# A change to a kernel

A Trainium2 kernel in raw Bass. Each change is traced through the code before it is run; then its result is given, and at the end why.

## The inputs

From the reference program:

~~~python
D_MODEL = 1024
BATCH = 1
SEQ = 256
DEPTH = 2
CHUNK = 64
N_MIXERS = 2
POOL_WINDOWS = (2, 4, 8, 16)
N_POOL_GROUPS = len(POOL_WINDOWS)
POOL_GROUP_DIM = D_MODEL // N_POOL_GROUPS
HEAD_DIM = 64
N_HEADS = D_MODEL // HEAD_DIM
Q_BLOCK = 128
D_FF_DENSE = ((8 * D_MODEL // 3 + 127) // 128) * 128
N_EXPERTS = 8
TOP_K = 2
D_FF_EXPERT = 7 * D_MODEL // 2
RMS_EPS = 1e-6
N_POOL_LAYERS = (DEPTH + 1) // 2
N_ATTN_LAYERS = DEPTH // 2
N_DENSE_LAYERS = (DEPTH + 1) // 2
N_MOE_LAYERS = DEPTH // 2
NEG_INF = -1e30
kernel_name = "hybrid_pool_fox_moe_trunk"
_drawn_inputs = setup_inputs
def setup_inputs(seed: int = 0) -> dict:
    key = jax.random.key(seed)
    ks = jax.random.split(key, 16)
    D, H = D_MODEL, N_HEADS
    def nrm(k, shape, fan_in):
        return jax.random.normal(k, shape, jnp.float32) * (fan_in ** -0.5)
    x = jax.random.normal(ks[0], (BATCH, SEQ, D), jnp.float32)
    norm_g = 1.0 + 0.05 * jax.random.normal(ks[1], (DEPTH, 4, D), jnp.float32)
    pool_w = nrm(ks[2], (N_POOL_LAYERS, N_POOL_GROUPS, POOL_GROUP_DIM, POOL_GROUP_DIM), POOL_GROUP_DIM)
    pool_scale = 1.0 + 0.1 * jax.random.normal(ks[3], (N_POOL_LAYERS, D), jnp.float32)
    attn_w_in = nrm(ks[4], (N_ATTN_LAYERS, D, 3 * D + H), D)
    attn_b_f = 3.0 + 0.5 * jax.random.normal(ks[5], (N_ATTN_LAYERS, H), jnp.float32)
    attn_w_out = nrm(ks[6], (N_ATTN_LAYERS, D, D), D)
    ffn_w_gate = nrm(ks[7], (N_DENSE_LAYERS, D, D_FF_DENSE), D)
    ffn_w_up = nrm(ks[8], (N_DENSE_LAYERS, D, D_FF_DENSE), D)
    ffn_w_down = nrm(ks[9], (N_DENSE_LAYERS, D_FF_DENSE, D), D_FF_DENSE)
    moe_w_router = nrm(ks[10], (N_MOE_LAYERS, D, N_EXPERTS), D)
    moe_w_gate = nrm(ks[11], (N_MOE_LAYERS, N_EXPERTS, D, D_FF_EXPERT), D)
    moe_w_up = nrm(ks[12], (N_MOE_LAYERS, N_EXPERTS, D, D_FF_EXPERT), D)
    moe_w_down = nrm(ks[13], (N_MOE_LAYERS, N_EXPERTS, D_FF_EXPERT, D), D_FF_EXPERT)
    return {"x": x, "norm_g": norm_g, "pool_w": pool_w, "pool_scale": pool_scale,
            "attn_w_in": attn_w_in, "attn_b_f": attn_b_f, "attn_w_out": attn_w_out,
            "ffn_w_gate": ffn_w_gate, "ffn_w_up": ffn_w_up, "ffn_w_down": ffn_w_down,
            "moe_w_router": moe_w_router, "moe_w_gate": moe_w_gate,
            "moe_w_up": moe_w_up, "moe_w_down": moe_w_down}
def setup_inputs(seed=0):
    import zlib
    import numpy as np
    out = dict(_drawn_inputs(seed))
    spreads = {}
    factors = {}
    for name, (base, spread) in spreads.items():
        noise = np.random.default_rng([zlib.crc32(name.encode()), seed]).standard_normal(out[name].shape)
        drawn = base * np.exp(spread * noise) if base else spread * noise
        out[name] = __import__('jax').numpy.asarray(drawn.astype(out[name].dtype))
    for name, factor in factors.items():
        out[name] = (out[name] * factor).astype(out[name].dtype)
    return out
~~~

## The kernel

This version passes the check below. Parts that the changes do not touch are left out, as marked.

~~~python
from contextlib import ExitStack, nullcontext
import numpy as np
import concourse.bass as bass
from concourse import mybir
P = 128
D = 1024
KB = D // P
T = 256
TB = T // P
HALF = 512
POOL_WINDOWS = (2, 4, 8, 16)
POOL_G = len(POOL_WINDOWS)
H = 16
HD = D // H
LO_ROW = 64
# ... lines 16 to 20 left out
E = 8
# ... lines 22 to 25 left out
UNIT = 2048
RAW_SLOTS = 10
EXTRA_SLOTS = 5
# ... lines 29 to 31 left out
QK_U0 = V_U0 + 4
OUT_U0 = QK_U0 + H // 2
# ... lines 34 to 61 left out
        for i, to in enumerate((sel, sel2)):
# ... lines 63 to 89 left out
def trunk(nc, x_d, norm_g, pool_w, pool_scale, w_in, b_f, w_out, ffn_gate, ffn_up, ffn_down,
# ... lines 91 to 97 left out
    AX = mybir.AxisListType
    with ExitStack() as ctx:
        def sb(name, shape, dt=f32):
            return ctx.enter_context(nc.sbuf_tensor(name, shape, dt))
        def sem(name):
            return ctx.enter_context(nc.semaphore(name))
        with nc.sbuf_tensor("order", [P, 8], f32) as order, nc.sbuf_tensor("order_i", [P, 8], u32) as order_i:
            pass
        gain_t = sb("gain_t", [P, KB])
        gain_t0 = sb("gain_t0", [P, KB])
        sums = sb("sums", [P, 8, TB, 2])
        root_t = sb("root_t", [P, 8, TB])
        rstd = sb("rstd", [P, 8, TB])
        gain_t6 = sb("gain_t6", [P, KB])
        bf = sb("bf", [H, 1])
        with nc.sbuf_tensor("raw_lo", [P, RAW_SLOTS, UNIT], f32r) as raw_lo:
            pass
        raw = sb("raw", [P, RAW_SLOTS, UNIT])
        w_hi = sb("w_hi", [P, SPLIT_SLOTS, UNIT], f32r)
        x = sb("x", [P, TB, D])
        xn = sb("xn", [P, TB, D])
# ... lines 119 to 124 stand in the diff
            pass
        with nc.sbuf_tensor("raw_h_lo", [P, UNIT], f32r) as raw_h_lo:
            pass
        with nc.sbuf_tensor("pool_y", [P, TB, D], f32) as pool_y:
            pass
        h_lo = sb("h_lo", [P, KB, T], f32r)
        with nc.sbuf_tensor("o_hi", [P, KB, T], f32r) as o_hi:
            pass
        y = sb("y", [P, TB, D])
        with nc.sbuf_tensor("gain", [P, 2, D], f32) as gain:
            pass
        h_b = sb("h_b", [P, KB, CAP_B])
        aT_b = sb("aT_b", [P, HALF])
        gain_last = sb("gain_last", [P, D])
        consts = sb("consts", [P, C_ALL])
        silu = sb("silu", [P, HALF])
        act = sb("act", [P, HALF])
        with nc.sbuf_tensor("aT_b2", [P, HALF], f32) as aT_b2:
            pass
        aT_hi = sb("aT_hi", [P, HALF], f32r)
        aT_lo = sb("aT_lo", [P, HALF], f32r)
        with nc.sbuf_tensor("small_w", [P, KB, H + E], f32) as small_w:
            pass
        ctab = sb("ctab", [P, 12, E])
        ahead = sb("ahead", [P, E, E])
        prod = sb("prod", [P, TB, 2, E])
        wf2 = sb("wf2", [P, KB, 2 * H], f32r)
        wr_g = sb("wr_g", [P, KB, E])
        with nc.sbuf_tensor("bands", [P, POOL_G, 3 * P], f32) as bands, \
                nc.sbuf_tensor("scale", [P, D], f32) as scale:
            pass
        with ExitStack() as attn:
            def sa(name, shape, dt=f32):
                return attn.enter_context(nc.sbuf_tensor(name, shape, dt))
            with nc.sbuf_tensor("w_hi_q", [P, UNIT], f32r) as w_hi_q:
                pass
            qk = sa("qk", [P, 2 * T])
            logit = sa("logit", [P, 2, 3 * P])
            pT = sa("pT", [P, 2, 3 * P])
            fz = sa("fz", [H, T])
            fe = sa("fe", [H, T])
            fl = sa("fl", [H, T])
            ncT = sa("ncT", [H, T])
            ncT2 = sa("ncT2", [LO_ROW + H, T], f32r)
# ... lines 169 to 172 left out
            with nc.sbuf_tensor("w_hi_h", [P, UNIT], f32r) as w_hi_h:
                pass
            head_row = sa("head_row", [LO_ROW + H, H, P], f32r)
            with nc.sbuf_tensor("silu_w", [P, HALF], f32) as silu_w, nc.sbuf_tensor("act_w", [P, HALF], f32) as act_w, \
                    nc.sbuf_tensor("aT_hi_w", [P, HALF], f32r) as aT_hi_w, \
                    nc.sbuf_tensor("aT_lo_w", [P, HALF], f32r) as aT_lo_w:
                pass
            with nc.sbuf_tensor("h_whole", [P, KB, T], f32) as h_whole:
                pass
            o_lo = sa("o_lo", [P, KB, T], f32r)
            with nc.sbuf_tensor("norm_rows", [KB, P], f32) as norm_rows, nc.sbuf_tensor("ident8", [KB, KB], f32) as ident8:
                pass
            with nc.sbuf_tensor("w_hi_v", [P, UNIT], f32r) as w_hi_v:
                pass
            v = sa("v", [P, TB, D])
            aT_hi_x = sa("aT_hi_x", [P, HALF], f32r)
            aT_lo_x = sa("aT_lo_x", [P, HALF], f32r)
        ye = sb("ye", [P, D])
        sel = sb("sel", [P, TB, P])
        gsel = sb("gsel", [P, TB, P])
        gselT = sb("gselT", [P, T])
# ... lines 194 to 213 left out
        with nc.sbuf_tensor("raw_extra_lo", [P, EXTRA_SLOTS - 1, UNIT], f32r) as raw_extra_lo:
            pass
        raw_extra = sb("raw_extra", [P, EXTRA_SLOTS - 1, UNIT])
        bank = [ctx.enter_context(nc.psum_tensor(f"bank{i}", [P, HALF], f32)) for i in range(8)]
# ... lines 218 to 228 left out
        unit_used = sem("unit_used")
# ... lines 230 to 235 left out
        heads_in = sem("heads_in")
# ... lines 237 to 255 left out
        out_in = sem("out_in")
        sq_done = sem("sq_done")
        dve = sem("dve")
        xn_done = sem("xn_done")
        tr_done = sem("tr_done")
        h_hi_done = sem("h_hi_done")
        h_lo_done = sem("h_lo_done")
        y0_psum = sem("y0_psum")
        y_done = sem("y_done")
        yg_done = sem("yg_done")
        x_done = sem("x_done")
        silu_done = sem("silu_done")
        act_done = sem("act_done")
        aT_psum = sem("aT_psum")
        aT_hi_done = sem("aT_hi_done")
        aT_lo_done = sem("aT_lo_done")
        small_hi = sem("small_hi")
        small_lo = sem("small_lo")
        f_psum = sem("f_psum")
        fz_done = sem("fz_done")
        fe_done = sem("fe_done")
# ... lines 277 to 282 stand in the diff
        mx_done = sem("mx_done")
        exp_done = sem("exp_done")
        p_done = sem("p_done")
        pT_psum = sem("pT_psum")
        pT_done = sem("pT_done")
        o_psum = sem("o_psum")
        o_hi_done = sem("o_hi_done")
        o_lo_done = sem("o_lo_done")
        out_half = sem("out_half")
        x_front = sem("x_front")
        x_t_done = sem("x_t_done")
        lg_psum = sem("lg_psum")
        gap_done = sem("gap_done")
        gexp_done = sem("gexp_done")
        m_done = sem("m_done")
        rank_psum = sem("rank_psum")
        rtab_done = sem("rtab_done")
        pairs_done = sem("pairs_done")
        gates_done = sem("gates_done")
        rank_copied = sem("rank_copied")
        sel_done = sem("sel_done")
# ... lines 304 to 317 left out
        for u in range(MOE_U0):
            on_slot[u % RAW_SLOTS] += 32 if QK_U0 <= u < OUT_U0 else 16
# ... lines 320 to 333 left out
        def raw_slot(s):
            if s == RAW_SLOTS:
                return raw_h[:, :]
            return raw[:, s, :] if s < RAW_SLOTS else raw_extra[:, s - RAW_SLOTS - 1, :]
        def lo_slot(s):
            if s == RAW_SLOTS:
                return raw_h_lo[:, :]
# ... lines 341 to 358 left out
        def hi_place(u):
            if u >= QK_U0:
# ... lines 361 to 384 left out
        def b_cols(s):
            return D if s < N_BG - 1 else HALF
# ... lines 387 to 419 left out
        def bank_blocks(phase, b):
            return bank[input_bank(phase, b)][:, :].rearrange("p (b n) -> p b n", n=T if phase == 0 else P)
        block = ctx.enter_context(nc.Block())
        @block.sync
        def _(sp):
# ... lines 425 to 428 left out
            def load(u, src, n):
                if u >= RAW_SLOTS:
                    sp.wait_ge(unit_used, u - RAW_SLOTS + 1)
# ... lines 432 to 436 left out
            sp.dma_start(scale[:, :], pool_scale.to_broadcast([P, D])).then_inc(scale_in, 16)
            sp.dma_start(gain[:, 1, :], norm_g[0, 1:2, :].to_broadcast([P, D])).then_inc(pool_gain_in, 16)
# ... lines 439 to 443 left out
            sp.dma_start(small_w[:, :, 0:H],
                         w_in[0, :, 3 * D:3 * D + H].rearrange("(k p) n -> p k n", p=P)).then_inc(small_in, 16)
# ... lines 446 to 450 left out
            for s in range(1, N_FS):
# ... lines 452 to 455 left out
                for i in range(units_f(s - 1)):
                    load(u_down(s - 1) + i, rows(ffn_down[0], f_block(s - 1) + 2 * i, 2, 0, D), D)
            for i in range(2):
                load(u_down(LAST_FS) + i, rows(ffn_down[0], f_block(LAST_FS) + 2 * i, 2, 0, D), D)
            for i in range(4):
                load(V_U0 + i, rows(w_in[0], 4 * (i % 2), 4, 2 * D + (i // 2) * HALF, HALF), HALF)
            for j in range(H // 2):
                u = QK_U0 + j
                sp.wait_ge(unit_used, u - RAW_SLOTS + 1)
                for i in range(2):
                    sp.dma_start(part(raw, u % RAW_SLOTS, T)[:, :, i * P:(i + 1) * P],
                                 rows(w_in[0], 0, KB, i * D + j * P, P)).then_inc(raw_in[u % RAW_SLOTS], 16)
            for i in range(4):
                load(OUT_U0 + i, rows(w_out[0], 2 * i, 2, 0, D), D)
            def matrix(w, e):
                return w[0, bass.ds(e, 1), :, :].rearrange("a k n -> (a k) n")
            def raw_free(p, j):
                pair, at = divmod(j, PAIR_UNITS)
                if at < ROUND_UNITS:
                    sp.wait_ge(unit_used, p * ROUND_UNITS + (pair * ROUND_UNITS + MOE_U0 + at + 1))
                else:
                    sp.wait_ge(b_used, p * (2 * ROUND_UNITS) + (pair * 2 * ROUND_UNITS + used_b(0, at)))
            def load_e(p, j, src, n):
# ... lines 479 to 481 left out
                elif EXPERT_RING[j] < RAW_SLOTS:
                    sp.wait_ge(unit_used, MOE_U0 - RAW_SLOTS + EXPERT_RING[j] + 1)
                else:
                    sp.wait_ge(*[(unit_used, OUT_U0), (unit_used, OUT_U0 + 1), (unit_used, MOE_U0), (x_done, 6),
                                 (x_done, 6)][EXPERT_RING[j] - RAW_SLOTS])
                sp.dma_start(blocks_of(raw_slot(s), n), src).then_inc(raw_in[s], 16)
            def expert_a(p, e, ahead=0):
                at = ahead * 2 * ROUND_UNITS
                gate_e, up_e, down_e = matrix(moe_gate, e), matrix(moe_up, e), matrix(moe_down, e)
                for s in range(-1, N_BG):
                    if s < N_BG - 1:
                        n, blocks = b_cols(s + 1), KB // units_b(s + 1)
                        for u in range(units_b(s + 1)):
                            load_e(p, at + j_gate(s + 1) + u, rows(gate_e, blocks * u, blocks, (s + 1) * D, n), n)
                    if s >= 0:
                        for u in range(2):
                            load_e(p, at + j_down(s, 0) + u, row_pairs(down_e, KB * s + 2 * u), UNIT)
                    if s < N_BG - 1:
                        for u in range(units_b(s + 1)):
                            load_e(p, at + j_up(s + 1) + u, rows(up_e, blocks * u, blocks, (s + 1) * D, n), n)
                    if s >= 0 and halves_a(s) == 2:
                        for u in range(2):
                            load_e(p, at + j_down(s, 1) + u, row_pairs(down_e, KB * s + 4 + 2 * u), UNIT)
            def expert_b(p, e):
                gate_e, up_e, down_e = matrix(moe_gate, e), matrix(moe_up, e), matrix(moe_down, e)
                for s in range(-1, N_BG):
                    if s < N_BG - 1:
                        n, blocks = b_cols(s + 1), KB // units_b(s + 1)
                        for u in range(units_b(s + 1)):
                            load_e(p, j_gate_b(s + 1) + u, rows(gate_e, blocks * u, blocks, (s + 1) * D, n), n)
                        for u in range(units_b(s + 1)):
                            load_e(p, j_up_b(s + 1) + u, rows(up_e, blocks * u, blocks, (s + 1) * D, n), n)
                    if s >= 0:
                        for u in range(units_b(s)):
                            load_e(p, j_down_b(s) + u, row_pairs(down_e, KB * s + 2 * u), UNIT)
# ... lines 517 to 532 left out
        def _(sc):
            def split_hi(to, source, arrived, used):
                sc.wait_ge(raw_in[source], arrived)
                if used is not None:
                    sc.wait_ge(unit_used, used)
                nc.scalar.activation(to, raw_slot(source), ACT.Copy).then_inc(hi_ready, 1)
            def hi(u):
# ... lines 540 to 561 left out
            def input_hi(phase, blocks=range(TB)):
                for b in [2 * tb + i for tb in blocks for i in range(2)]:
                    sc.wait_ge(tr_done, 4 * phase + b + 1)
                    nc.scalar.activation(input_part(h_hi, phase, b), bank_blocks(phase, b),
                                         ACT.Copy).then_inc(h_hi_done, 1)
            def gained(k, columns, tb):
                return nc.scalar.activation(h_whole[:, k, tb * P:(tb + 1) * P], columns, ACT.Copy, scale=gain_t[:, k:k + 1])
# ... lines 569 to 573 left out
            def dense_hi(tb):
# ... lines 575 to 578 left out
                nc.scalar.activation(h_hi[:, :, tok], h_whole[:, :, tok], ACT.Copy).then_inc(h_hi_done, 1)
# ... lines 580 to 586 left out
            for half in range(2):
                cols = slice(half * HALF, (half + 1) * HALF)
                nc.scalar.activation(xn[:, 0, cols], x[:, 0, cols], ACT.Copy, scale=rstd[:, 0, 0:1]).then_inc(xn_half, 1)
# ... lines 590 to 593 left out
            for b in (2, 3):
                sc.wait_ge(tr_done, b + 1)
                for i in range(4):
                    k = 4 * (b - 2) + i
                    step = nc.scalar.activation(h_whole[:, k, P:T], bank[b][:, i * P:(i + 1) * P], ACT.Copy,
                                                scale=gain_t0[:, k:k + 1])
# ... lines 600 to 609 left out
            hi(WHOLE_UNITS)
# ... lines 611 to 618 left out
            hi(WHOLE_UNITS + 1)
            sc.wait_ge(small_in, 64)
            nc.scalar.activation(wf2[:, :, 0:H], small_w[:, :, 0:H], ACT.Copy).then_inc(small_hi, 1)
            def silu_dense(s, tb):
                if tb == 0:
                    sc.wait_ge(unit_used, u_gate(s) + units_f(s))
                if s > 0:
                    sc.wait_ge(act_done, at_f(s - 1, tb))
                if s == 0:
                    for t in range(TB):
                        cols = slice(t * FG, (t + 1) * FG)
                        step = nc.scalar.activation(silu[:, cols], bank[4][:, cols], ACT.Silu, scale=rstd[:, 2, t:t + 1])
                    step.then_inc(silu_done, 1)
                else:
                    nc.scalar.activation(silu_d[tb][:, :], bank[tb][:, :], ACT.Silu,
                                         scale=rstd[:, 2, tb:tb + 1]).then_inc(silu_done, 1)
            def aT_high(to, q):
                sc.wait_ge(aT_psum, q)
                nc.scalar.activation(to[:, :], bank[2][:, :], ACT.Copy).then_inc(aT_hi_done, 1)
            def aT_high_dense(s, tb):
# ... lines 639 to 642 left out
                elif s > 0:
                    sc.wait_ge(unit_used, u_down(s - 1) + units_f(s - 1))
                nc.scalar.activation(aT_dense(s, tb)[0][:, :], bank[2 + tb][:, :], ACT.Copy).then_inc(aT_hi_done, 1)
            split_dense = [WHOLE_UNITS + 2]
            def hi_upto(u):
                while split_dense[0] <= u:
                    hi(split_dense[0])
# ... lines 650 to 672 left out
            post_squares(3, 1, ffn_out, (unit_used, V_U0), in_xn, after=5)
            squares(4, 1)
            hi_upto(QK_U0)
            input_hi(2, [1])
            sc.wait_ge(fz_done, 1)
            nc.scalar.activation(fe[:, :], fe[:, :], ACT.Exp, scale=-1.0).then_inc(fe_done, 1)
            sc.wait_ge(fe_done, 1)
            nc.scalar.activation(fl[:, :], fe[:, :], ACT.Ln, bias=1.0).then_inc(fl_done, 1)
            for half in range(2):
                sc.wait_ge(unit_used, V_U0 + half + 3)
                for tb in range(TB):
                    nc.scalar.activation(v[:, tb, half * HALF:(half + 1) * HALF], bank[4 + 2 * tb + half][:, :],
                                         ACT.Copy).then_inc(v_done, 1)
                if half == 0:
                    hi(QK_U0 + 1)
            def pT_copy(j):
                for i in range(2):
                    sc.wait_ge(pT_psum, 2 * j + i + 1)
                    if j > 0:
                        sc.wait_ge(o_psum, j)
                    nc.scalar.activation(pT[:, i, :], bank[4 + i][:, 0:3 * P], ACT.Copy).then_inc(pT_done, 1)
            def out_hi(j):
                sc.wait_ge(o_psum, j + 1)
# ... lines 696 to 705 stand in the diff
                for i in range(2):
                    for b in range(TB):
                        sc.wait_ge(mx_done, 2 * j + i + 1)
                        nc.scalar.activation(logit[:, i, b * P:(2 * b + 1) * P], logit[:, i, b * P:(2 * b + 1) * P],
                                             ACT.Exp, bias=nmx[:, j, 2 * i + b:2 * i + b + 1],
                                             accum_out=den[:, j, 2 * i + b:2 * i + b + 1]).then_inc(exp_done, 1)
            hi(OUT_U0 + 2)
            pT_copy(H // 2 - 1)
            out_hi(H // 2 - 1)
            hi(OUT_U0 + 3)
            def attn_out(tb, half):
                return bank[(3, 7, 1, 2)[2 * tb + half]][:, :]
            hi(MOE_U0)
            sc.wait_ge(eps_done, 1)
            nc.scalar.activation(root_t[:, 6, 1:2], root_t[:, 7, 0:1], ACT.Sqrt).then_inc(sqrt_done, 1)
            post_squares(5, 0, attn_out, (y0_psum, 3), in_xn, after=7)
            for half in range(2):
                sc.wait_ge(*((out_half, 1), (unit_used, MOE_U0))[half])
                nc.scalar.activation(in_xn(1, half), attn_out(1, half), ACT.Square,
                                     accum_out=sums[:, 5, 1, half:half + 1]).then_inc(sq_done, 1)
                if half == 0:
                    sc.wait_ge(sq_done, sq_at(5, 1) - 1)
                    nc.scalar.activation(root_t[:, 6, 0:1], sums[:, 5, 1, 0:1], ACT.Copy, scale=1.0 / D,
# ... lines 729 to 731 left out
            nc.scalar.activation(root_t[:, 5, 0:1], sums[:, 5, 1, 1:2], ACT.Sqrt, scale=1.0 / D,
                                 bias=root_t[:, 6, 0:1]).then_inc(sqrt_done, 1)
            def residual_copied(tb):
                for b in (2 * tb, 2 * tb + 1):
                    sc.wait_ge(tr_done, 4 * 3 + b + 1)
                    nc.scalar.activation(input_part(x_t, 3, b), bank_blocks(3, b), ACT.Copy).then_inc(x_t_done, 1)
# ... lines 738 to 742 left out
            nc.scalar.activation(root_t[:, 5, :], sums[:, 6, :, 0], ACT.Sqrt, scale=1.0 / D,
                                 bias=root_t[:, 7, 0:1]).then_inc(sqrt_done, 1)
            for j in range(1, 3):
                hi(MOE_U0 + j)
            def he_hi(p, ahead=0):
                for i in range(2):
                    sc.wait_ge(he_psum, p * 3 + (3 * ahead + i + 1))
                    nc.scalar.activation(h_e[:, 0, 4 * i:4 * i + 4, :], bank_blocks(3, 6 + i),
                                         ACT.Copy).then_inc(he_hi_done, 1)
# ... lines 752 to 754 left out
            hi(MOE_U0 + 3)
            nc.scalar.activation(root_t[:, 7, 1:2], consts[:, C_ONES:C_ONES + 1], ACT.Silu)
            pairs = [None]
            def pair(p):
# ... lines 759 to 769 left out
                def silu_halves(s):
                    for h in range(halves_a(s)):
                        sc.wait_ge(unit_used, used(last_gate(s)))
                        sc.wait_ge(act_done, q0 + (2 * s - 1 + h if s else 0))
                        nc.scalar.activation(silu_a[h][:, :], bank[gate_bank[h]][:, :], ACT.Silu).then_inc(silu_done, 1)
                def aT_high_a(s, h):
                    if h == 1:
                        sc.wait_ge(unit_used, used(j_down(s, 0) + 1))
                    elif s > 0:
                        sc.wait_ge(unit_used, used(j_down(s - 1, 1) + 1))
# ... lines 780 to 782 left out
                for s in range(N_BG):
                    hi_to(min(before_transpose(s) + 2, ROUND_UNITS - 1))
                    aT_high_a(s, 0)
                    if s == 1:
                        sc.wait_ge(gT_psum, p * 2 + 1)
                        nc.scalar.activation(gselT[:, :], bank[3][:, 0:T], ACT.Copy).then_inc(gT_done, 1)
# ... lines 789 to 794 left out
                nc.scalar.activation(h_b[:, :, :], bank[6][:, :].rearrange("p (k c) -> p k c", c=CAP_B),
                                     ACT.Copy).then_inc(h_b_done, 1)
                sc.wait_ge(unit_used, used(ROUND_UNITS - 1))
                nc.scalar.activation(ye[:, 0:HALF], bank[4][:, :], ACT.Copy).then_inc(ye_act, 1)
                for s in range(N_BG):
# ... lines 800 to 803 left out
                    if s == 0:
                        sc.wait_ge(gT_psum, p * 2 + 2)
                        nc.scalar.activation(gselT[:, :], bank[3][:, 0:T], ACT.Copy).then_inc(gT_done, 1)
# ... lines 807 to 814 left out
                nc.scalar.activation(ye[:, 0:HALF], bank[4][:, :], ACT.Copy).then_inc(ye_act, 1)
# ... lines 816 to 835 left out
        def _(ve):
# ... lines 837 to 845 left out
            def lo(u):
                split_lo(hi_slot(u), slot_of(u), u + 1 - WHOLE_UNITS)
            def lo_half(u, half):
                cols = slice(half * (UNIT // 2), (half + 1) * (UNIT // 2))
# ... lines 850 to 854 left out
            def root(n, first, blocks=1):
# ... lines 856 to 860 left out
                nc.vector.tensor_scalar(m4, total, 0.25 / D, 0.25 * EPS, ALU.mult, ALU.add)
                link(nc.vector.tensor_scalar(m, total, 1.0 / D, EPS, ALU.mult, ALU.add))
# ... lines 863 to 874 left out
                last = nc.vector.scalar_tensor_tensor(rstd[:, n, first:first + blocks], p, -15.0 / 16, r,
# ... lines 876 to 882 left out
            def quick_root(n, first, blocks, sqrt_at, mean=False):
# ... lines 884 to 888 left out
                if mean:
                    nc.vector.tensor_scalar(m, total, 1.0 / D, EPS, ALU.mult, ALU.add).then_inc(mean_done, 1)
                link(nc.vector.tensor_scalar(half_m, total, -0.5 / D, -0.5 * EPS, ALU.mult, ALU.add))
# ... lines 892 to 924 left out
            def input_lo(phase, blocks=range(TB)):
                for b in [2 * tb + i for tb in blocks for i in range(2)]:
                    ve.wait_ge(h_hi_done, h_at(phase, b))
                    nc.vector.tensor_tensor(input_part(h_lo, phase, b), bank_blocks(phase, b),
                                            input_part(h_hi, phase, b).bitcast(f32),
# ... lines 930 to 932 left out
            def add_halves(tb):
                for half in range(2):
                    cols = slice(half * HALF, (half + 1) * HALF)
                    nc.vector.scalar_tensor_tensor(x[:, tb, cols], pool_y[:, tb, cols], rstd[:, 1, tb:tb + 1], x[:, tb, cols],
                                                   ALU.mult, ALU.add).then_inc((x_half, x_done)[half], 1)
            def dense_lo(tb):
                ve.wait_ge(h_hi_done, h_at(1, 2 * tb))
                tok = slice(tb * P, (tb + 1) * P)
                nc.vector.tensor_tensor(h_lo[:, :, tok], h_whole[:, :, tok], h_hi[:, :, tok].bitcast(f32),
# ... lines 942 to 955 left out
            def pooled(tb):
                for half in range(2):
                    ve.wait_ge(*((pool_psum, tb + 1), ((y0_psum, 1), (unit_used, 1))[tb])[half])
                    cols = slice(half * HALF, (half + 1) * HALF)
                    nc.vector.tensor_tensor(y[:, tb, cols], bank[4 + 2 * tb + half][:, :], scale[:, cols],
# ... lines 961 to 964 left out
                    step = nc.vector.tensor_tensor(pool_y[:, tb, cols], y[:, tb, cols], gain[:, 1, cols], ALU.mult)
# ... lines 966 to 978 left out
            for k in range(4):
                step = nc.vector.tensor_scalar(h_whole[:, 4 + k, P:T], bank[3][:, k * P:(k + 1) * P],
# ... lines 981 to 984 left out
            lo(WHOLE_UNITS)
# ... lines 986 to 994 left out
            def gated_dense(s, tb):
                ve.wait_ge(silu_done, at_f(s, tb))
                if tb == 0:
                    ve.wait_ge(unit_used, u_up(s) + units_f(s))
# ... lines 999 to 1019 left out
            def lo_upto(u):
                while split_dense[0] <= u:
                    lo(split_dense[0])
# ... lines 1023 to 1050 left out
            scale_bank(3, 1, y, ffn_out, (unit_used, V_U0), True)
# ... lines 1052 to 1057 left out
            lo_half(V_U0 + 3, 1)
            input_lo(2, [1])
            ve.wait_ge(small_in, 64)
            ve.wait_ge(f_psum, 1)
            link(nc.vector.tensor_scalar(fz[:, :], bank[1][0:H, 0:T], bf[:, 0:1], None, ALU.add))
            nc.vector.scalar_tensor_tensor(fe[:, :], fz[:, :], -1.0, fz[:, :], ALU.mult, ALU.max).then_inc(fz_done, 1)
            link(nc.vector.tensor_scalar(fz[:, :], fz[:, :], -1.0, 0.0, ALU.mult, ALU.max))
            lo(QK_U0)
            ve.wait_ge(fl_done, 1)
            link(nc.vector.tensor_tensor(fz[:, :], fz[:, :], fl[:, :], ALU.add))
            nc.vector.tensor_tensor_scan(ncT[:, :], fz[:, :], fz[:, :], 0.0, ALU.add, ALU.bypass).then_inc(dve, 1)
            steps[0] += 1
            nc.vector.memset(ncT2[:, :].bitcast(f32), 0.0).then_inc(dve, 1)
            steps[0] += 1
            ve.wait_ge(dve, steps[0])
            link(nc.vector.tensor_copy(ncT2[0:H, :], ncT[:, :]))
            nc.vector.tensor_tensor(ncT2[LO_ROW:LO_ROW + H, :], ncT[:, :], ncT2[0:H, :].bitcast(f32),
                                    ALU.subtract).then_inc(ncT_done, 1)
            lo(QK_U0 + 1)
            def out_lo(j):
                ve.wait_ge(o_hi_done, j + 1)
# ... lines 1079 to 1088 stand in the diff
                    if j > 0:
                        ve.wait_ge(pT_psum, 2 * (j - 1) + i + 1)
                    for b in range(TB):
                        step = nc.vector.tensor_tensor_reduce(
                            out=logit[:, i, b * P:(2 * b + 1) * P], in0=bank[1 + i][:, b * P:(2 * b + 1) * P],
                            in1=consts[:, C_MASK + b * P:C_MASK + (2 * b + 1) * P], scale=1.0, scalar=NEG_INF,
                            op0=ALU.add, op1=ALU.max, accum_out=mx[:, j, 2 * i + b:2 * i + b + 1])
                    link(step)
                    nc.vector.tensor_scalar(nmx[:, j, 2 * i:2 * i + 2], mx[:, j, 2 * i:2 * i + 2], -1.0, None,
                                            ALU.mult).then_inc(mx_done, 1)
                if j > 0:
                    out_lo(j - 1)
                for i in range(2):
                    ve.wait_ge(exp_done, 4 * j + 2 * i + 2)
                    link(nc.vector.reciprocal(rden[:, j, 2 * i:2 * i + 2], den[:, j, 2 * i:2 * i + 2]))
                    for b in range(TB):
                        lt = logit[:, i, b * P:(2 * b + 1) * P]
                        step = nc.vector.tensor_scalar(lt, lt, rden[:, j, 2 * i + b:2 * i + b + 1], None, ALU.mult)
                    step.then_inc(p_done, 1)
            lo(OUT_U0 + 2)
            out_lo(H // 2 - 1)
            lo(OUT_U0 + 3)
# ... lines 1111 to 1116 left out
            link(nc.vector.tensor_scalar(first, iota8, 0.0, float(2 * T * E), ALU.is_equal, ALU.mult))
# ... lines 1118 to 1151 left out
            nc.vector.tensor_tensor(xn[:, 0, HALF:D], x[:, 0, HALF:D], gain[:, 0, HALF:D], ALU.mult).then_inc(xn_done, 1)
# ... lines 1153 to 1159 left out
            link(nc.vector.tensor_scalar(away[:, :, :], mboth[:, :, 0:1], float(-2 * T), float(2 * T),
# ... lines 1161 to 1168 left out
            lo(MOE_U0)
# ... lines 1170 to 1182 left out
            lo(MOE_U0 + 1)
            he_lo(0, halves=[1])
            lo(MOE_U0 + 2)
            lo(MOE_U0 + 3)
# ... lines 1187 to 1218 left out
            def pair(p):
# ... lines 1220 to 1237 left out
                def gated_halves(s):
                    for h in range(halves_a(s)):
                        ve.wait_ge(silu_done, q0 + (2 * s + h + 1))
                        ve.wait_ge(unit_used, used(last_up(s)))
# ... lines 1242 to 1262 left out
                ve.wait_ge(unit_used, used(ROUND_UNITS - 1))
                nc.vector.tensor_copy(ye[:, HALF:D], bank[5][:, :]).then_inc(ye_dve, 1)
# ... lines 1265 to 1311 left out
        def _(pe):
            mm = nc.tensor.matmul
            def three(out, a_hi, a_lo, b_hi, b_lo, first, last):
                mm(out, a_hi, b_hi, start=first, stop=False)
                mm(out, a_hi, b_lo, start=False, stop=False)
                return mm(out, a_lo, b_hi, start=False, stop=last)
            def keep_warm(n, source=ident, to=bank[0]):
                for _ in range(n):
                    mm(to[:, 0:P], source, source, start=True, stop=True)
# ... lines 1321 to 1335 left out
            def three_t(to, wide, n):
                for k in range(KB):
                    step = three(to, wide[:, k, 0:n], wide[:, k, n:2 * n], h_hi[:, k, :], h_lo[:, k, :],
# ... lines 1339 to 1341 left out
            def pooled_band(tb, k, source):
                at = tb * P if source == 0 else T
                return mm(bank[2 * tb + k // 4][:, (k % 4) * P:(k % 4 + 1) * P], xn[:, source, k * P:(k + 1) * P],
# ... lines 1345 to 1348 left out
            mm(bank[7][:, 0:KB], norm_rows[:, :], ident8[:, :], start=True, stop=True).then_inc(row_psum, 1)
# ... lines 1350 to 1357 left out
            def pool_mixed(tb, groups):
                tok = slice(tb * P, (tb + 1) * P)
                for g in groups:
# ... lines 1361 to 1363 left out
                    for i in range(2):
                        k = 2 * g + i
                        step = mm(to, h_whole[:, k, tok], pool_weights[:, k, :], start=(i == 0), stop=(i == 1))
                    if g % 2 == 1:
                        step.then_inc((pool_psum, (y0_psum, unit_used)[tb])[g // 2], 1)
# ... lines 1369 to 1381 left out
            def ffn_first(u, to, tb, blocks):
                weights_u = part(raw, u, FG)
                tok = slice(tb * P, (tb + 1) * P)
                for k in blocks:
# ... lines 1386 to 1388 left out
                    step = mm(to[:, tb * FG:(tb + 1) * FG], h_whole[:, k, tok], weights_u[:, k, :], start=(k == 0),
# ... lines 1390 to 1400 left out
            ffn_first(u_gate(0), bank[4], 1, range(KB)).then_inc(unit_used, 1)
            ffn_first(u_up(0), bank[5], 1, range(KB)).then_inc(unit_used, 1)
            pe.wait_ge(h_lo_done, h_at(1, 3))
            def ffn_wide(u, i, banks, free):
                hi, lo = weights(u + i, HALF)
                for tb in range(TB):
# ... lines 1407 to 1409 left out
                    for k in range(4):
                        kb = 4 * i + k
                        step = three(banks[tb][:, :], h_hi[:, kb, tok], h_lo[:, kb, tok], hi[:, k, :], lo[:, k, :],
                                     kb == 0, kb == KB - 1)
                step.then_inc(unit_used, 1)
# ... lines 1415 to 1423 left out
            def ffn_down(s, i, blocks, between=None):
                hi, lo = weights(u_down(s) + i, D)
                for tb in blocks:
                    for half in range(2):
                        cols = slice(half * HALF, (half + 1) * HALF)
                        for f in range(2):
                            high, low = aT_dense(s, 0 if s == 0 else tb)
                            at = f * T + tb * P if s == 0 else (2 * i + f) * P
                            step = three(bank[4 + 2 * tb + half][:, :], high[:, at:at + P], low[:, at:at + P],
                                         hi[:, f, cols], lo[:, f, cols], s == 0 and f == 0,
# ... lines 1434 to 1436 left out
                if TB - 1 in blocks:
                    step.then_inc(unit_used, 1)
# ... lines 1439 to 1467 left out
            def v_unit(i, blocks=range(TB)):
                hi, lo = weights(V_U0 + i, HALF)
                for tb in blocks:
                    tok = slice(tb * P, (tb + 1) * P)
                    for k in range(4):
                        kb = 4 * (i % 2) + k
                        step = three(bank[4 + 2 * tb + i // 2][:, :], h_hi[:, kb, tok], h_lo[:, kb, tok],
                                     hi[:, k, :], lo[:, k, :], kb == 0, kb == KB - 1)
                if TB - 1 in blocks:
                    step.then_inc(unit_used, 1)
            def forget(tb):
                tok = slice(tb * P, (tb + 1) * P)
                for k in range(KB):
                    step = three(bank[1][0:H, tok], wf2[:, k, 0:H], wf2[:, k, H:2 * H], h_hi[:, k, tok],
                                 h_lo[:, k, tok], k == 0, k == KB - 1)
# ... lines 1483 to 1498 left out
                    pe.wait_ge(v_done, 4)
                for i in range(2):
                    pe.wait_ge(p_done, 2 * j + i + 1)
                    if j > 0:
                        pe.wait_ge(pT_done, 2 * (j - 1) + i + 1)
                    for c in range(3):
                        step = nc.tensor.transpose(bank[4 + i][:, c * P:(c + 1) * P], logit[:, i, c * P:(c + 1) * P],
                                                   ident)
                    step.then_inc(pT_psum, 1)
            def head_outputs(j):
                if j > 0:
                    pe.wait_ge(o_lo_done, j)
                for i in range(2):
                    pe.wait_ge(pT_done, 2 * j + i + 1)
                    c = (2 * j + i) * HD
                    to = bank[6][i * HD:(i + 1) * HD, :]
                    mm(to[:, 0:T], v[:, 0, c:c + HD], pT[:, i, 0:T], start=True, stop=False)
                    step = mm(to[:, P:T], v[:, 1, c:c + HD], pT[:, i, T:3 * P], start=False, stop=True)
                step.then_inc(o_psum, 1)
            for j in range(H // 2):
                hi, lo = weights(QK_U0 + j, T)
# ... lines 1520 to 1527 stand in the diff
                pe.wait_ge(q_done, j + 1)
                pe.wait_ge(k_done, j + 1)
                if j > 0:
                    pe.wait_ge(mx_done, 2 * (j - 1) + 2)
                def logits(i, b):
                    return bank[1 + i][:, b * P:b * P + (b + 1) * P]
                if j == 0:
                    pe.wait_ge(ncT_done, 1)
                    pe.wait_ge(heads_in, 16)
                for b in range(TB):
                    for i in range(2):
                        h0 = i * HD
                        mm(logits(i, b), qk[h0:h0 + HD, b * P:(b + 1) * P], qk[h0:h0 + HD, T:T + (b + 1) * P],
                           start=True, stop=False)
                    for i in range(2):
                        step = mm(logits(i, b), head_row[:, 2 * j + i, :], ncT2[:, 0:(b + 1) * P], start=False,
                                  stop=True)
                        if b == TB - 1:
                            step.then_inc(s_psum, 1)
                if j > 0:
                    head_outputs(j - 1)
            def out_part(w, tb):
                hi, lo = weights(OUT_U0 + w, D)
                tok = slice(tb * P, (tb + 1) * P)
                for half in range(2):
                    cols = slice(half * HALF, (half + 1) * HALF)
                    for i in range(2):
                        k = 2 * w + i
                        step = three(bank[(3, 7, 1, 2)[2 * tb + half]][:, :], o_hi[:, k, tok], o_lo[:, k, tok],
                                     hi[:, i, cols], lo[:, i, cols], k == 0, k == KB - 1)
                    if w == 3 and tb == 1 and half == 0:
                        step.then_inc(out_half, 1)
                if w == 3 and tb == 0:
                    step.then_inc(y0_psum, 1)
                if tb == 1:
                    step.then_inc(unit_used, 1)
            pe.wait_ge(o_lo_done, 4)
            out_part(0, 0)
            out_part(1, 0)
            pe.wait_ge(mx_done, H)
            out_part(0, 1)
            heads_transposed(H // 2 - 1)
# ... lines 1570 to 1588 left out
            def router(tb):
                for k in range(KB):
                    if k % 4 == 0:
                        pe.wait_ge(x_t_done, 2 * tb + k // 4 + 1)
                    step = mm(bank[4 + tb][:, 0:P], x_t[:, k, tb * P:(tb + 1) * P], repeated(wr_g[:, k, :]),
# ... lines 1594 to 1602 left out
            mm(bank[5][:, 0:P], before, both[0], start=True, stop=True)
            mm(bank[5][:, P:2 * P], ones, both[0], start=True, stop=False)
            mm(bank[5][:, P:2 * P], before, both[1], start=False, stop=True).then_inc(rank_psum, 1)
            mm(bank[4][:, 0:P], ones, both[0], start=True, stop=False)
            mm(bank[4][:, 0:P], ones, both[1], start=False, stop=True).then_inc(rank_psum, 1)
            def gather(ready, slots):
                pe.wait_ge(sel_ready, ready)
                for k in range(KB):
                    at = (k % (HALF // slots)) * slots
                    for tb in range(TB):
                        step = mm(bank[6 + k * slots // HALF][:, at:at + slots], xn[:, tb, k * P:(k + 1) * P],
# ... lines 1614 to 1623 left out
            def expert_in(p, j, s, banks, units, tokens=None):
                n = b_cols(s)
                for u in units:
                    if tokens is not None and u in (0, 2):
                        pe.wait_ge(he_lo_done, tokens + u // 2)
                    hi, lo = weights_e(p, j + u, n)
                    for i in range(UNIT // n):
                        k = u * (UNIT // n) + i
                        for h in range(halves_a(s)):
                            cols = slice(h * HALF, (h + 1) * HALF)
                            step = three(bank[banks[h]][:, :], h_e[:, 0, k, :], h_e[:, 1, k, :], hi[:, i, cols],
                                         lo[:, i, cols], k == 0, k == KB - 1)
                    step.then_inc(unit_used, 1)
# ... lines 1637 to 1640 left out
            def pair(p):
# ... lines 1642 to 1645 left out
                def in_b(j, s, to):
                    units, n = units_b(s), b_cols(s) // 2
                    for u in range(units):
                        w = raw_b(j + u, 2 * n)
                        for i in range(KB // units):
                            k = u * (KB // units) + i
                            for t in range(2):
                                step = mm(to[t * CAP_B:(t + 1) * CAP_B, 0:n], h_b[:, k, :], w[:, i, t * n:(t + 1) * n],
# ... lines 1654 to 1656 left out
                def down_b(s, some=None):
                    units = units_b(s)
                    for u in some or range(units):
                        w = raw_b(j_down_b(s) + u, D)
                        for i in range(2):
                            g, m = divmod(2 * u + i, units)
                            for t in range(2):
                                step = mm(bank[4][t * CAP_B:(t + 1) * CAP_B, :],
# ... lines 1665 to 1683 left out
                def down_a(s, h):
                    pe.wait_ge(aT_lo_done, q0 + (2 * s + h + 1))
                    for i in range(2):
                        hi, lo = weights_e(p, j_down(s, h) + i, D)
                        for half in range(2):
                            cols = slice(half * HALF, (half + 1) * HALF)
                            for f in range(2):
                                blk = slice((2 * i + f) * P, (2 * i + f + 1) * P)
                                step = three(bank[4 + half][:, :], aT_hi[:, blk], aT_lo[:, blk], hi[:, f, cols],
                                             lo[:, f, cols], s == 0 and h == 0 and i == 0 and f == 0,
                                             s == N_BG - 1 and i == 1 and f == 1)
                        step.then_inc(unit_used, 1)
# ... lines 1696 to 1722 left out
                for tb in range(TB):
                    for half in range(2):
                        mm(bank[4 + 2 * tb + half][:, :], gselT[:, tb * P:(tb + 1) * P],
# ... lines 1726 to 1734 left out
                def old_sums():
                    pe.wait_ge(gT_done, p * 2 + 2)
                    for tb in range(TB):
                        for half in range(2):
                            cols = slice(half * HALF, (half + 1) * HALF)
                            mm(last_out(tb, half), ident, y[:, tb, cols], start=True, stop=False)
# ... lines 1741 to 1763 left out
                with pair_follows(pe, p, pairs):
# ... lines 1765 to 1768 left out
                    for tb in range(TB):
                        for half in range(2):
                            rows_t = slice(half * CAP_B, (half + 1) * CAP_B)
                            mm(bank[4 + 2 * tb + half][:, :], gselT[rows_t, tb * P:(tb + 1) * P], ye[rows_t, 0:HALF],
# ... lines 1773 to 1780 left out
            for tb in range(TB):
                for half in range(2):
                    rows_t = slice(half * CAP_B, (half + 1) * CAP_B)
                    mm(last_out(tb, half), gselT[rows_t, tb * P:(tb + 1) * P], ye[rows_t, 0:HALF], start=False,
                       stop=True).then_inc(last_psum, 1)
        @block.gpsimd
        def _(po):
            free = {3: (x_done, 2), 4: (x_done, 2), 5: (x_done, 4), 6: (xn_done, 2), 7: (he_lo_done, 2)}
            for n in range(3, 8):
                po.wait_ge(*free[n])
                po.dma_start(gain[:, n % 2, :],
                             norm_g[n // 4, n % 4:n % 4 + 1, :].to_broadcast([P, D])).then_inc(gain_in[n % 2], 16)
# ... lines 1793 to 1797 left out
                if n == 4:
                    po.wait_ge(unit_used, V_U0 + 2)
                    po.dma_start(head_row[:, :, :], heads_d.bitcast(f32r)).then_inc(heads_in, 16)
# ... lines 1801 to 1864 left out
def _constants():
# ... lines 1866 to 1874 left out
    tok = np.arange(T)
    bands = np.zeros((P, POOL_G, 3 * P), np.float32)
    for g, w in enumerate(POOL_WINDOWS):
        full = ((tok[:, None] <= tok[None, :]) & (tok[:, None] > tok[None, :] - w)) / np.minimum(tok + 1, w)[None, :]
        full = full - np.eye(T)
        bands[:, g, 0:T] = full[0:P]
        bands[:, g, T:] = full[P:, P:]
# ... lines 1882 to 1885 left out
def kernel(**inputs):
# ... lines 1887 to 1893 left out
    args.append(nc.dram_tensor("out_x", (1, T, D), mybir.dt.float32, kind="ExternalOutput").ap())
# ... lines 1895 to 1897 left out
~~~

## The check

Each version is built for the chip and then run in the instruction-level simulator with its race detector on. The run must end, and the outputs must be finite and agree with the reference within bounds. A version can fail by a data race, a semaphore race, a deadlock, NaN or inf, wrong values, a read of memory that it has not written, or a refusal by the build. The simulator fills memory that was never written with NaN and refuses most reads of bytes that still belong to an earlier tile. The race detector takes semaphore waits and drains, with what follows from them, as order. Queue order serves between TensorE's matmuls and transposes, except in the row-tile case below; on another engine it does not order a compute instruction's write after an earlier compute instruction's read, whatever the distance. It also counts as data races, when nothing orders them, two engines on one PSUM bank and 32-partition quadrant, reads included; two matmuls from different row tiles of one tiling mode into one bank and quadrant; and two Pool instructions in which different Q7 cores both read or both write the same 16 partitions, the cores being counted from each operand's start partition. A wait on an engine's compute instruction covers its earlier compute instructions. Most reads of SBUF or PSUM bytes last written under another tensor's name are refused, padding included.

## Change 1, to the kernel above

~~~diff
--- before.py
+++ after.py
@@ -119,6 +119,8 @@
         with nc.sbuf_tensor("x_t", [P, KB, T], f32) as x_t:
             pass
         with nc.sbuf_tensor("h_e", [P, 2, KB, P], f32r) as h_e:
+            pass
+        with nc.sbuf_tensor("h_both", [P, 2, KB, T], f32r) as h_both:
             pass
         h_hi = sb("h_hi", [P, KB, T], f32r)
         with nc.sbuf_tensor("raw_h", [P, UNIT], f32) as raw_h:
@@ -277,6 +279,8 @@
         fl_done = sem("fl_done")
         ncT_done = sem("ncT_done")
         v_done = sem("v_done")
+        q_psum = sem("q_psum")
+        q_part = sem("q_part")
         q_done = sem("q_done")
         k_done = sem("k_done")
         s_psum = sem("s_psum")
@@ -696,10 +700,10 @@
                 nc.scalar.activation(o_hi[:, j, :], bank[6][:, 0:T], ACT.Copy).then_inc(o_hi_done, 1)
             for j in range(H // 2):
                 hi(QK_U0 + j + 2)
-                sc.wait_ge(unit_used, QK_U0 + j + 1)
+                sc.wait_ge(q_psum, j + 1)
                 if j > 0:
                     sc.wait_ge(s_psum, 2 * j)
-                nc.scalar.activation(qk[:, 0:T], bank[0][:, 0:T], ACT.Copy, scale=HD ** -0.5).then_inc(q_done, 1)
+                nc.scalar.activation(qk[:, 0:T], bank[0][:, T:2 * T], ACT.Copy, scale=HD ** -0.5).then_inc(q_part, 1)
                 if j > 0:
                     pT_copy(j - 1)
                     out_hi(j - 1)
@@ -1079,10 +1083,11 @@
                 nc.vector.tensor_tensor(o_lo[:, j, :], bank[6][:, 0:T], o_hi[:, j, :].bitcast(f32),
                                         ALU.subtract).then_inc(o_lo_done, 1)
             for j in range(H // 2):
+                ve.wait_ge(q_part, j + 1)
+                nc.vector.scalar_tensor_tensor(qk[:, 0:T], bank[0][:, 0:T], HD ** -0.5, qk[:, 0:T], ALU.mult,
+                                               ALU.add).then_inc(q_done, 1)
                 ve.wait_ge(unit_used, QK_U0 + j + 1)
-                if j > 0:
-                    ve.wait_ge(s_psum, 2 * j)
-                nc.vector.tensor_copy(qk[:, T:2 * T], bank[3][:, 0:T]).then_inc(k_done, 1)
+                nc.vector.tensor_tensor(qk[:, T:2 * T], bank[3][:, 0:T], bank[3][:, T:2 * T], ALU.add).then_inc(k_done, 1)
                 lo(QK_U0 + j + 2)
                 for i in range(2):
                     ve.wait_ge(s_psum, 2 * j + i + 1)
@@ -1520,8 +1525,10 @@
                 for i in range(2):
                     for k in range(KB):
                         cols = slice(i * P, (i + 1) * P)
-                        step = three(bank[3 * i][:, 0:T], hi[:, k, cols], lo[:, k, cols],
-                                     h_hi[:, k, :], h_lo[:, k, :], k == 0, k == KB - 1)
+                        mm(bank[3 * i][:, :], hi[:, k, cols], h_both[:, :, k, :], start=k == 0, stop=False)
+                        step = mm(bank[3 * i][:, 0:T], lo[:, k, cols], h_hi[:, k, :], start=False, stop=k == KB - 1)
+                    if i == 0:
+                        step.then_inc(q_psum, 1)
                 step.then_inc(unit_used, 1)
                 if j > 0:
                     heads_transposed(j - 1)
~~~

### Trace

1. Hunks in order.
 - Allocation: `h_both` `[P, 2, KB, T]` f32r is opened and closed just before `h_hi`.
 - Semaphores `q_psum` and `q_part` are added.
 - ScalarE: waits on `q_psum`, reads `bank[0][:, T:2 * T]`, writes `qk[:, 0:T]`, increments `q_part`.
 - VectorE: waits on `q_part`, adds scaled `bank[0][:, 0:T]` into `qk[:, 0:T]`, increments `q_done`. The copy of k becomes a sum of the two halves of `bank[3]`, and its `s_psum` wait goes.
 - TensorE: three matmuls per block become two, the first 512 wide with moving operand `h_both[:, :, k, :]`. `q_psum` rises after i = 0.

2. Where does `h_both` lie? A tensor whose `with` body is `pass` gives its space back at once, so `x_t`, `h_e`, `h_both` and `h_hi` start at one address. `h_hi` takes 8 * 256 * 4 = 8192 bytes per partition. Next, `raw_h`, `raw_h_lo` and `pool_y` open and close at the address after it, 8192 bytes each, and `h_lo` is then placed there, also 8192 bytes. `h_both` is 2 * 8192 = 16384 bytes, so `h_both[:, 0]` covers `h_hi` and `h_both[:, 1]` covers `h_lo`. No permanent space is added. The address arithmetic is exact.

3. Product arithmetic. For k = 0 the first matmul puts hi·h_hi in columns 0 to 255 and hi·h_lo in columns 256 to 511. The second adds lo·h_hi to columns 0 to 255. For k = 3 both matmuls accumulate; at k = 7 the second carries stop. The output is 512 fp32, exactly one bank. The start matmul clears the bank's bits and sets all 512 columns, so later ones add in both halves. Adding the halves gives the same three products as `three`, in another summation order. This part closes.

4. Does the moving operand fit? `h_both[:, :, k, :]` has 128 partitions in dim 0, then step 2048 count 2, then step 1 count 256: 512 moving elements, the maximum for a matmul. Dim 0 alone selects partitions. Legal in shape.

5. Who writes the bytes of `h_both` under that name? The printed writers for phase 2 are `nc.scalar.activation(input_part(h_hi, phase, b), ...)` and `nc.vector.tensor_tensor(input_part(h_lo, phase, b), ...)`. They write under `h_hi` and `h_lo`. The diff adds no write to `h_both`, and the name did not exist before, so no left-out line of the earlier program can write it either. The first read is at j = 0, i = 0, k = 0: `mm(bank[3 * i][:, :], hi[:, k, cols], h_both[:, :, k, :], ...)`.
 The check states that most reads of bytes last written under another tensor's name are refused. Both 1024-byte runs of this read were last written under `h_hi` and `h_lo`. Their freshness and addresses do not help, since ownership is the test. This read occurs on every schedule.

6. Could the dtype or a view exempt it? `h_both` is a separate `nc.sbuf_tensor`, not a `bitcast` or slice of `h_hi`. The printed accesses elsewhere keep one name per datum: `h_whole` is written and read as `h_whole`, and `h_hi[:, :, tok].bitcast(f32)` stays on its own tensor. No exemption is printed.

7. ScalarE and VectorE on `bank[0]`. ScalarE reads it after `q_psum` reaches j + 1, when TensorE has moved to `bank[3]`. VectorE reads it only after `q_part` reaches j + 1, so the two readers do not meet in one bank. For trip j + 1 TensorE overwrites `bank[0]` after its earlier waits `q_done` >= j + 1 and `k_done` >= j + 1 from trip j. Closed.

8. The lost `s_psum` wait. At j = 3 ScalarE waits `s_psum` >= 6 before writing `qk[:, 0:T]`, then raises `q_part` to 4; VectorE waits for 4. The logits of trip 2 that read `qk` are therefore complete before VectorE writes `qk[:, T:2 * T]`. At j = 0 there is no earlier reader in the loop. Transitively ordered, so no race.

9. Semaphore counts and deadlock. Over H // 2 = 8 trips `q_psum`, `q_part`, `q_done` and `k_done` each rise once per trip, each with one printed incrementing engine. At j = 0 the chain is TensorE q, ScalarE part, VectorE sum, then TensorE's `q_done` wait; at j = 7 the value is 8 throughout. TensorE issues both q and k before it waits, so this chain has no cycle. The guards within `hi` are left out, but their place ahead of the q wait is unchanged.

10. VectorE operands. The q operation has one PSUM input and one SBUF input, with an immediate scale; legal. The k operation, `tensor_tensor(qk[:, T:2 * T], bank[3][:, 0:T], bank[3][:, T:2 * T], ALU.add)`, has two tensor inputs from PSUM. The Trainium skill's PSUM page states that VectorE may take at most one, and that trn2 reads the second as zeros with no error. On the chip this drops the hi·h_lo part of k, an error of low-order size. Whether the builder refuses such an operand is not shown; if it does, that refusal would precede any run. The page speaks of a silent fault rather than a refusal.

11. Ranking. The name mismatch in step 5 is certain under the stated check and comes at the first projection matmul, before the VectorE sum of k. The double PSUM input is a second fault, reached later in the run; a build-time refusal of it is the main rival outcome. Ordering and counts hold. The forecast is a refused read of `h_both`, whose bytes belong to `h_hi` and `h_lo`.

Verdict before the run: it reads memory that it has not written, or goes out of bounds (chance of passing: 6 in 100).

### Result

The version was refused by the build.

~~~text
AssertionError: tensor_tensor: in0 and in1 cannot both be in PSUM; an instruction reads at most one non-scalar input from PSUM (copy one to SBUF first)
  line 1902, in kernel: trunk(nc, *args)
  line 839, in trunk: @block.vector
  line 1090, in _: nc.vector.tensor_tensor(qk[:, T:2 * T], bank[3][:, 0:T], bank[3][:, T:2 * T], ALU.add).then_inc(k_done, 1)
~~~

## Trying a fix

Step 10: the refused `in0` and `in1` are `bank[3][:, 0:T]` and `bank[3][:, T:2 * T]`, line 1090. One half must first pass through SBUF; `qk[:, T:2 * T]` is free. Step 5's `h_both` needs one owning tensor, with `h_hi` and `h_lo` as its views.

~~~diff
--- before.py
+++ after.py
@@ -121,14 +121,14 @@
         with nc.sbuf_tensor("h_e", [P, 2, KB, P], f32r) as h_e:
             pass
-        with nc.sbuf_tensor("h_both", [P, 2, KB, T], f32r) as h_both:
-            pass
-        h_hi = sb("h_hi", [P, KB, T], f32r)
-        with nc.sbuf_tensor("raw_h", [P, UNIT], f32) as raw_h:
-            pass
-        with nc.sbuf_tensor("raw_h_lo", [P, UNIT], f32r) as raw_h_lo:
-            pass
-        with nc.sbuf_tensor("pool_y", [P, TB, D], f32) as pool_y:
-            pass
-        h_lo = sb("h_lo", [P, KB, T], f32r)
+        with nc.sbuf_tensor("h_first", [P, KB, T], f32r) as h_first:
+            with nc.sbuf_tensor("raw_h", [P, UNIT], f32) as raw_h:
+                pass
+            with nc.sbuf_tensor("raw_h_lo", [P, UNIT], f32r) as raw_h_lo:
+                pass
+            with nc.sbuf_tensor("pool_y", [P, TB, D], f32) as pool_y:
+                pass
+        h_both = sb("h_both", [P, 2, KB, T], f32r)
+        h_hi = h_both[:, 0, :, :]
+        h_lo = h_both[:, 1, :, :]
         with nc.sbuf_tensor("o_hi", [P, KB, T], f32r) as o_hi:
             pass
@@ -1088,5 +1088,6 @@
                                                ALU.add).then_inc(q_done, 1)
                 ve.wait_ge(unit_used, QK_U0 + j + 1)
-                nc.vector.tensor_tensor(qk[:, T:2 * T], bank[3][:, 0:T], bank[3][:, T:2 * T], ALU.add).then_inc(k_done, 1)
+                link(nc.vector.tensor_copy(qk[:, T:2 * T], bank[3][:, T:2 * T]))
+                nc.vector.tensor_tensor(qk[:, T:2 * T], bank[3][:, 0:T], qk[:, T:2 * T], ALU.add).then_inc(k_done, 1)
                 lo(QK_U0 + j + 2)
                 for i in range(2):
~~~

Each VectorE instruction now has at most one PSUM tensor input, and `link`, used likewise for `ncT2`, should order the copy before the sum. `h_both` owns both 8192-byte halves, and `raw_h` and `pool_y` keep their address over the second, so the space total is unchanged. The main risk is a left-out use of `h_hi` or `h_lo` that needs a tensor handle, or a refusal of the 3-D moving operand, which the first stop hid. A pass is likely. Chance of passing: 80 in 100.

The patched version passed the check.

The run confirms that the two hunks together pass the check; neither was tested alone, and the patched version was not run on a chip. The patch cures the refused operand and keeps the 512-wide product. It costs one more VectorE instruction and a `link` between copy and sum. That `link` orders the pair is inferred from its printed uses, its body being left out. ScalarE could instead copy `bank[3][:, T:2 * T]`, with a semaphore to VectorE.

## Why change 1 failed

A VectorE instruction may take at most one non-scalar input from PSUM. The builder asserts this, and the Trainium skill's PSUM page states the same limit. `bank` is built with `nc.psum_tensor`, so two column ranges of it are two PSUM inputs. Before the change the k line was a `tensor_copy` from `bank[3][:, 0:T]`, with one PSUM input. The assertion fires while the `@block.vector` body is traced, so no wait, value or memory owner is tested.

On a chip. The build refuses this version, so no program exists and nothing reaches a chip.

The trace in hindsight. Step 10 found the deciding line and quoted the one-input limit, then left open whether the builder enforces it. Step 11 ranked the `h_both` read first and called the double PSUM input a fault "reached later in the run"; that ranking is the false step, since the build comes before any run. It compared a fault of a run with an illegal operand that stands in the instruction itself. The check builds each version before it runs it and lists "a refusal by the build" among the failures. With `bank` made by `nc.psum_tensor`, the printed code and that order favoured a refusal by the build, though the check does not say which operands the build refuses. The skill page speaks of zeros and no error; the message shows that the builder asserts beforehand.

The name mismatch of step 5 was never reached, because the build stopped first. Under the stated ownership rule it is likely a second fault. The patched version does not have it: `h_both` is allocated once with `sb`, and `h_hi` and `h_lo` are views of it. Its pass does not show what the old allocation would have done in a run. Recounting steps 2, 3, 8 and 9 finds no wrong number.

To carry over. When a change gives a VectorE instruction two tensor inputs, count the non-scalar ones that lie in PSUM, whether in one bank or in two: at most one may. Rank an illegal operand, which the build can refuse, ahead of any fault that needs a run.
